# A change to a kernel

A Trainium2 kernel in raw Bass. Each change is traced through the code before it is run; then its result is given, and at the end why.

## The inputs

From the reference program:

~~~python
D_MODEL = 1024
BATCH = 1
SEQ = 512
DEPTH = 1
EPS = 1e-6
D_FF = 2816
N_MOD = 9
GLA_HEADS = 4
GLA_DK = D_MODEL // 2
GLA_DV = D_MODEL
GLA_HK = GLA_DK // GLA_HEADS
GLA_HV = GLA_DV // GLA_HEADS
GLA_RANK = 16
GLA_TAU = 16.0
GLA_CHUNK = 64
FOX_HEADS = 16
FOX_HD = D_MODEL // FOX_HEADS
FOX_W = FOX_HEADS * FOX_HD
Q_BLOCK = 128
SPLITS = (GLA_DK, GLA_DK, GLA_DV, GLA_RANK, GLA_DV, FOX_W, FOX_W, FOX_W, FOX_HEADS, D_MODEL, D_MODEL)
IN_COLS = 2 * GLA_DK + 2 * GLA_DV + GLA_RANK + 3 * FOX_W + FOX_HEADS + 2 * D_MODEL
NSA_HEADS = 8
NSA_GROUPS = 2
NSA_HPG = NSA_HEADS // NSA_GROUPS
NSA_DH = 64
CMP_STRIDE = 16
CMP_LEN = 2 * CMP_STRIDE
CMP_HIDDEN = 128
SEL_BLOCK = 64
SEL_TOPK = 16
WINDOW = 512
NSA_QBLOCK = 64
FORCE_BONUS = 1e4
RET_HEADS = 8
RET_DK = 64
RET_DV = 64
RET_CHUNK = 128
ROPE_BASE = 10000.0
NEG = -1e30
NSA_QW = NSA_HEADS * NSA_DH
NSA_KVW = NSA_GROUPS * NSA_DH
RET_QW = RET_HEADS * RET_DK
RET_VW = RET_HEADS * RET_DV
IN_W = sum(IN_WIDTHS)
def setup_inputs(seed=0):
    out = dict(first_inputs(seed))
    for name, value in second_inputs(seed + 1).items():
        if name != "x":
            out[name + "_2"] = value
    return out
def setup_inputs(seed=0):
    import zlib
    import numpy as np
    out = dict(_drawn_inputs(seed))
    spreads = {}
    factors = {'g_post': 2.71,
     'b_a': 4.386,
     'b_f': 56.464,
     'g_gla': 4.439,
     'ada_b_2': 4.115,
     'norm1_w_2': 6.657,
     'norm2_w_2': 5.734,
     'cmp_k_pe_2': 25.947,
     'cmp_v_pe_2': 38.864,
     'ret_norm_w_2': 27.466,
     'norm3_w_2': 23.212,
     'final_norm_w_2': 8.629}
    for name, (base, spread) in spreads.items():
        noise = np.random.default_rng([zlib.crc32(name.encode()), seed]).standard_normal(out[name].shape)
        drawn = base * np.exp(spread * noise) if base else spread * noise
        out[name] = __import__('jax').numpy.asarray(drawn.astype(out[name].dtype))
    for name, factor in factors.items():
        out[name] = (out[name] * factor).astype(out[name].dtype)
    return out
~~~

## The kernel

This version passes the check below. Parts that the changes do not touch are left out, as marked.

~~~python
from contextlib import ExitStack
import numpy as np
import concourse.bass as bass
from concourse import mybir
ALU = mybir.AluOpType
ACT = mybir.ActivationFunctionType
AX = mybir.AxisListType
F32 = mybir.dt.float32
F32R = mybir.dt.float32r
BF16 = mybir.dt.bfloat16
P = 128
D = 1024
T = 512
# ... lines 14 to 22 left out
NC = T // 16 - 1
LEVELS = (128, 64, 32, 16, 8, 4, 2)
# ... lines 25 to 71 left out
        self.engine, self.sem, self.base, self.k, self.per, self.i = engine, sem, 0, 0, 0, 0
# ... lines 73 to 108 left out
    k, before = turn(c), c
# ... lines 110 to 112 left out
def build(nc, A, stages=STAGES, last=True):
    phases, n_slabs = plan(stages)
    ds = bass.ds
    with ExitStack() as ctx:
        def sem(name):
            return ctx.enter_context(nc.semaphore(name))
        cursor = [nc.sbuf_base + (-nc.sbuf_base) % 64]
        def sb(name, shape, dt=F32):
            size = int(np.prod(shape[1:])) * {BF16: 2}.get(dt, 4)
            if size >= 1024:
                cursor[0] += -cursor[0] % 512
            t = nc.alloc_sbuf_tensor_at(name, shape, dt, offset=cursor[0])
            cursor[0] += size + (-size) % 64
            assert cursor[0] <= nc.sbuf_usable_end, (name, cursor[0] - nc.sbuf_usable_end)
            return t
# ... lines 128 to 143 left out
        cursor[0] = h_at
# ... lines 145 to 158 left out
        ssacc_at = cursor[0]
        ssacc = sb("ssacc", [P, T])
        sq = sb("sq", [P, 2, T])
        rstd_at = cursor[0]
        rstd = sb("rstd", [P, T])
        end = cursor[0]
        fkl = []
        for z, at in enumerate((ssacc_at, rstd_at)):
            cursor[0] = at
            fkl.append(sb(f"fk_lo_{'ab'[z]}", [P, T], F32R))
        cursor[0] = end
# ... lines 170 to 172 left out
        cursor[0] = silu_at
# ... lines 174 to 187 left out
        cursor[0] = shared
# ... lines 189 to 191 left out
        cursor[0] = shared
# ... lines 193 to 198 left out
        cs = sb("cs", [P, T])
# ... lines 200 to 218 left out
        gla_at, cursor[0] = cursor[0], oal_at + (KT - HG) * T * 4
        lax = sb("lax", [P, HG, T])
        cursor[0] = gla_at
# ... lines 222 to 225 left out
        cursor[0] = ob_at
# ... lines 227 to 232 left out
        fneg = (fneg0, sq)
        pb = sb("pb", [P, 4, T])
        pt = sb("pt", [P, 2, TT, T])
        cursor[0] = wa2_at
# ... lines 237 to 241 left out
        cursor[0] = att_at
        mg = sb("mg", [P, KT, T])
        sga1 = sb("sga1", [P, T])
        mt = sb("mt", [P, 2, T])
        cursor[0] = shared
# ... lines 247 to 252 stand in the diff
        orl = sb("or_lo", [P, NP, T], F32R)
        gates_at = cursor[0]
# ... lines 255 to 257 left out
        cursor[0] = gates_at
        w1 = sb("w1", [P, 2, 16, P])
        cursor[0] = m2_at
        kss = [sb(f"ks_{z}", [P, T], F32R) for z in "ab"]
        kws = [sb(f"kw_{z}", [P, T], F32R) for z in "ab"]
        ksl = [sb(f"ks_lo_{z}", [P, T], F32R) for z in "ab"]
        kwl = [sb("kw_lo_a", [P, T], F32R), kwl_b]
# ... lines 265 to 271 stand in the diff
        cmask = sb("cmask", [P, TT, NC])
        cvalid = sb("cvalid", [P, TT])
        loop_at = cursor[0]
# ... lines 275 to 281 left out
        cursor[0] = loop_at
# ... lines 283 to 286 left out
        nnm = sb("nnm", [P, 16])
        nrs = sb("nrs", [P, 16])
        nri = sb("nri", [P, 16])
# ... lines 290 to 296 stand in the diff
        rqkh = sb("rqk_hi", [P, 2, T], F32R)
        rqkl = sb("rqk_lo", [P, 2, T], F32R)
# ... lines 299 to 305 stand in the diff
        rad = sb("rad", [P, 4, T])
# ... lines 307 to 312 stand in the diff
        cursor[0] = m2_at
        mh2 = sb("m2_hi", [P, KT, T], F32R)
        ml2 = sb("m2_lo", [P, KT, T], F32R)
# ... lines 316 to 319 left out
        ST, SC2, TP, OV = (ctx.enter_context(nc.psum_tensor(f"bank{b}", [P, T], F32)) for b in range(4, 8))
        SC = [SC0, SC1]
        TB = [TP, ST]
# ... lines 323 to 332 left out
        def halves(h):
            return slice(HALF * h, HALF * (h + 1))
        def head_at(a):
            return slice(64 * a, 64 * (a + 1))
        def scratch(n):
            return (SC0, OV)[n % 2][:, 0:HALF]
        def squared(t):
            return (SC0, OV)[t % 2][:]
# ... lines 341 to 375 left out
        f_qh, n_kh, n_qh, n_pv = sem("f_qh"), sem("n_kh"), sem("n_qh"), sem("n_pv")
        r_qkh, r_qkl = sem("r_qkh"), sem("r_qkl")
        p_sum, p_hi, p_lo = sem("p_sum"), sem("p_hi"), sem("p_lo")
# ... lines 379 to 389 stand in the diff
        def lin(c, n=0, i=0):
            return c + n * i if n else c
        def stage_of(kind, n):
            return STAGES.index((kind, n))
        heads = {}
        for _, _, m, _ in phases:
            heads[m], heads[m + 1] = SC2, TP
# ... lines 397 to 403 left out
        def _(sp):
            W = A["slabs"]
            def first_slabs(*cs):
                for c in cs:
# ... lines 408 to 427 left out
            for kind, first, _, _ in phases[1:] + [("end", n_slabs, 0, 0)]:
# ... lines 429 to 445 left out
                if kind == "mix1":
                    for dst, name in ((lmask, "lmask"), (segm, "segm")):
                        sp.dma_start(dst[:], A[name]).then_inc(m1_in, 16)
                if kind == "mix2":
                    for dst, name in ((w1, "w1"), (w2, "w2"), (cpe, "cpe"), (causal, "causal"), (cmask, "cmask"), (cvalid, "cvalid")):
                        sp.dma_start(dst[:], A[name]).then_inc(m2_in, 16)
# ... lines 452 to 460 left out
        def _(pool):
            def low(c, n=0, i=0):
                s = slot(c)
                pool.wait_ge(hi_done, lin(order(c, n) + 1, n, i))
                nc.gpsimd.tensor_tensor(wl[s][:], raw[s][:], wh[s][:], ALU.subtract).then_inc(lo_done, 1)
            def h_low(p, half):
                hc, done = halves(half), 16 * p + 8 * half
                for n in range(KT):
                    pool.wait_ge(hh_done, done + n + 1)
                    nc.gpsimd.tensor_tensor(hl[:, n, hc], xr[:, n, hc], hh[:, n, hc], ALU.subtract).then_inc(h_done, 1)
            pool.wait_ge(lo_done, AHEAD + len(ONCE))
            at = AHEAD + len(ONCE)
            for b, (_, first, _, _) in enumerate(phases[1:] + [("end", n_slabs, 0, 0)], 1):
# ... lines 474 to 491 left out
        def _(act):
            chain = Chain(act, act_chain)
            def high(c, n=0, i=0):
# ... lines 495 to 498 left out
                nc.scalar.activation(wh[s][:], raw[s][:], ACT.Copy).then_inc(hi_done, 1)
# ... lines 500 to 510 left out
            def root(dst, src):
                nc.scalar.activation(dst, src, ACT.Sqrt, scale=1.0 / D, bias=epsc[:, 0:1]).then_inc(std_done, 1)
            def std(b, half):
# ... lines 514 to 529 left out
            def out_tiles(b, c, m, per, late=()):
                nxt = c + KT * per
                table(ACT.Sqrt)
                for t in range(PLAIN[b]):
# ... lines 534 to 538 left out
                    if TWO[b]:
# ... lines 540 to 545 left out
                        nc.scalar.activation(squared(t) if t else ssacc[:], src, ACT.Square).then_inc(sq_done, 1)
                        if t < len(late):
                            ada_load(late[t])
                    else:
# ... lines 550 to 552 left out
                        nc.scalar.activation(sq[:, t % 2] if t else ssacc[:], x[:, t], ACT.Square).then_inc(sq_done, 1)
                if per > 1:
                    high(nxt)
            def out_halves(b, c, m, half):
                hc, t0, bk = halves(half), PLAIN[b], acc[(m + PLAIN[b] + half) % 2]
                if not TWO[b]:
# ... lines 559 to 561 left out
                    for t in range(t0, KT):
                        nc.scalar.activation(sq[:, t % 2, hc], x[:, t, hc], ACT.Square).then_inc(sqh_done, 1)
# ... lines 564 to 568 left out
                for t in range(t0, KT):
                    src = bk[:, halves(t - t0)]
                    act.wait_ge(ssadd, SSADD[b] + t - 1)
                    nc.scalar.activation(sq[:, t % 2, hc], src, ACT.Square).then_inc(sqh_done, 1)
# ... lines 573 to 635 left out
            def leave(dst, m, func=ACT.Copy, **kw):
                nc.scalar.activation(dst, bank(m)[:], func, **kw).then_inc(acc_free[m % 2], 1)
            def leave_turned(dst, m):
# ... lines 639 to 641 left out
                nc.scalar.activation(out[:, :, 1], src[:, :, 1, ::-1], ACT.Copy).then_inc(acc_free[m % 2], 1)
            def mix1(c, m, _):
                act.wait_ge(slab_done, c)
                step(c, ahead=False)
                nc.scalar.activation(nar[:], bank(m)[0:48, :], ACT.Copy).then_inc(acc_free[m % 2], 1)
# ... lines 647 to 649 left out
                def logits(h):
                    act.wait_ge(la_ready, h + 1)
                    b = COLS["b_a"] + h
                    nc.scalar.activation(lax[:, h], (SC0, SC1, OV, ST)[h][:], ACT.Identity, bias=cols[:, b:b + 1]).then_inc(la_x, 1)
# ... lines 654 to 722 left out
            def gla_exponentials(i, levels=range(len(LEVELS))):
# ... lines 724 to 731 left out
                for t in range(TT):
                    tile_cs = cs[:, P * t:P * (t + 1)]
                    ins = nc.scalar.activation(ek[:, P * t:P * (t + 1)], tile_cs[:, ::-1] if t % 2 else tile_cs, ACT.Exp, scale=-1.0,
                                               bias=cs[:, P * t + P - 1:P * t + P])
# ... lines 736 to 747 left out
            def gla_head(c, m, i, ahead, values=(0, 1)):
# ... lines 749 to 755 left out
                nc.scalar.activation(ac0[:], SC2[:], ACT.Copy).then_inc(g_cross_out, 1)
                act.wait_ge(g_cross, 2 * i + 2)
                nc.scalar.activation(ac1[:], ST[:, 0:2 * P], ACT.Copy).then_inc(g_cross_out, 1)
# ... lines 759 to 763 left out
                nc.scalar.activation(osq[:, 0], OV[:], ACT.Square).then_inc(g_osq, 1)
                nc.scalar.activation(osq[:, 1], TP[:], ACT.Square).then_inc(g_osq, 1)
# ... lines 766 to 778 left out
                for e in range(2):
                    act.wait_ge(g_gated, 2 * i + e + 1)
                    nc.scalar.activation(oah[:, ds(2 * i + e, 1)].rearrange("p a t -> p (a t)"), og[:, e], ACT.Copy)\
# ... lines 782 to 790 left out
            def fox_step(c, m, z, i, u):
                step(c + z, 4, i)
                if z == 0:
                    for a in range(2):
                        ins = nc.scalar.activation(fqs[a][head_at(a), u], acc[m % 2][head_at(a)], ACT.Copy, scale=0.125)
                    ins.then_inc(f_qh, 1)
                elif z == 1:
                    for a in range(2):
                        nc.scalar.activation(fks[a][head_at(a), u], acc[(m + 1) % 2][head_at(a)], ACT.Copy)
                    for a in range(2):
                        ins = nc.scalar.activation(fks[a][head_at(1 - a), u], acc[(m + 1) % 2][head_at(a)], ACT.Copy)
# ... lines 802 to 807 left out
            def fox_pair(c, m, i, u, slabs):
# ... lines 809 to 813 left out
                def turned(j):
                    a, t = j % 2, j // 2
                    act.wait_ge(f_t, 8 * i + j + 1)
                    nc.scalar.activation(pt[:, a, 0:t + 1, P * t:P * (t + 1)],
                                         TB[a][:, 0:P * (t + 1)].rearrange("p (k q) -> p k q", q=P), ACT.Copy).then_inc(f_te, 1)
# ... lines 819 to 840 left out
                nc.scalar.activation(obh[:, ds(i, 1)].rearrange("p a t -> p (a t)"), OV[:], ACT.Copy).then_inc(f_hi, 1)
            def mix2(c, m, _):
                for u, dst in enumerate((craw[:, 0], craw[:, 1], kss, vst[:, 0], kws, vst[:, 1])):
                    step(c + u, ahead=u > 0)
                    if u in (2, 4):
                        for a in range(2):
                            ins = nc.scalar.activation(dst[a][head_at(a)], acc[(m + u) % 2][head_at(a)], ACT.Copy)
                        ins.then_inc(n_kh, 1)
                    else:
                        leave(dst, m + u)
                    if u in (3, 5):
                        act.wait_ge(n_kh, (u - 1) // 2)
                        for a in range(2):
                            keys = (kss, kws)[u // 4][a]
                            nc.scalar.activation(keys[head_at(1 - a)], keys[head_at(a)], ACT.Copy)
                step(c + 6)
                nc.scalar.activation(gt24[:], acc[(m + 6) % 2][0:24, :], ACT.Sigmoid).then_inc(acc_free[(m + 6) % 2], 1)
                for kv in range(2):
                    act.wait_ge(n_hid, kv + 1)
                    nc.scalar.activation(chid[:, kv, :, 0:NC], (SC0, SC2)[kv][:, 0:2 * NC].rearrange("p (g n) -> p g n", g=2), ACT.Silu)\
                        .then_inc(n_act, 1)
                act.wait_ge(n_cw, 1)
# ... lines 863 to 869 stand in the diff
                nsa_query(m)
                with act.Fori(0, NP - 1) as i:
                    nsa_pair(c, m, i, 4)
                nsa_pair(c, m, NP - 1, 3)
# ... lines 874 to 880 stand in the diff
                    ret_step(c, m, z, 0)
                ret_rounded(0)
                ret_step(c, m, 3, 0)
# ... lines 884 to 894 left out
                for j in range(KT):
# ... lines 896 to 899 left out
                    nc.scalar.activation(mh2[:, j], mt2[:, j % 2], ACT.Copy).then_inc(q_hi, 1)
# ... lines 901 to 904 left out
            def nsa_query(m):
                nc.scalar.activation(nq[:], acc[m % 2][:], ACT.Copy, scale=0.125).then_inc(n_qh, 1)
                for a in range(2):
                    ins = nc.scalar.activation(nqs[a][head_at(a)], acc[m % 2][head_at(a)], ACT.Copy, scale=0.125)
                ins.then_inc(n_qh, 1)
            def nsa_pair(c, m, i, slabs):
# ... lines 911 to 915 left out
                def turned(j):
# ... lines 917 to 920 left out
                    nc.scalar.activation(npt[:, j % 2, 0:t + 1, P * t:P * (t + 1)],
                                         TB[j % 2][:, 0:P * (t + 1)].rearrange("p (k q) -> p k q", q=P), ACT.Copy).then_inc(n_te, 1)
                act.wait_ge(n_cd, i + 1)
                nc.scalar.activation(cb[:, :, 0:NC], cb[:, :, 0:NC], ACT.Exp).then_inc(n_ce, 1)
                for b in range(8 + 1):
# ... lines 926 to 931 left out
                        turned(2 * b - 2)
                    if b:
# ... lines 934 to 940 stand in the diff
                        leave(sga2[:, ds(2 * i + u, 1)].rearrange("p a t -> p (a t)"), m + 1 + u)
                    if b == (7 if slabs == 4 else 6):
# ... lines 943 to 950 left out
                nc.scalar.activation(onh[:, ds(i, 1)].rearrange("p a t -> p (a t)"), OV[:], ACT.Copy).then_inc(n_hi, 1)
            def decays(i):
                return A["rdec"][ds(2 * i, 2)].rearrange("a p t -> p a t")
            def ret_step(c, m, z, i):
# ... lines 955 to 958 left out
                elif z < 3:
                    act.wait_ge(r_qk, 2 * i)
                    src, scale = acc[(m + z) % 2], (1.0, 0.125)[z - 1]
                    nc.scalar.activation(rqr[:, z - 1], src[:], ACT.Copy, scale=scale)
                    for at in range(0, P, 32):
                        turn_at = at + (32 if at % 64 == 0 else -32)
                        ins = nc.scalar.activation(rtmp[at:at + 32, z - 1], src[turn_at:turn_at + 32], ACT.Copy,
# ... lines 966 to 969 left out
            def ret_rounded(i):
                for z in range(2):
                    act.wait_ge(r_qk, 2 * i + z + 1)
                    nc.scalar.activation(rqkh[:, z], rqk[:, z], ACT.Copy).then_inc(r_qkh, 1)
            def ret_high(i):
                act.wait_ge(r_g, i + 1)
                nc.scalar.activation(orh[:, ds(i, 1)].rearrange("p a t -> p (a t)"), rout[:], ACT.Copy).then_inc(r_hi, 1)
            def ret_pair(c, m, i, last_pair, behind):
# ... lines 978 to 983 left out
                among(0)
                if not last_pair:
# ... lines 986 to 991 stand in the diff
                nc.scalar.activation(ro[:], OV[:], ACT.Copy).then_inc(r_ro, 1)
                among(1)
                act.wait_ge(r_var, i + 1)
                nc.scalar.activation(rstd[:], TP[:], ACT.Sqrt, bias=epsc[:, 0:1]).then_inc(r_std, 1)
# ... lines 996 to 1005 left out
            for n in range(0, KT, 2):
                act.wait_ge(x_in[n // 2], 16)
                nc.scalar.activation(y[:, n], x[:, n], ACT.Square).then_inc(sx_done, 1)
            act.wait_ge(x_std, 1)
            nc.scalar.activation(silu_c[:, 0, 0:T], SC0, ACT.Copy)
            nc.scalar.activation(silu_c[:, 0, T:D], OV[:], ACT.Copy).then_inc(silu_c_done, 1)
# ... lines 1012 to 1016 left out
            nc.scalar.activation(rstd[:], SC1, ACT.Copy).then_inc(x_std, 1)
            high(1)
            for n in range(KT):
# ... lines 1020 to 1025 left out
                nc.scalar.activation((SC0, OV)[n % 2][:], xr[:, n], ACT.Identity, bias=bias, scale=scale).then_inc(u_done, 2)
# ... lines 1027 to 1036 left out
        def _(dve):
# ... lines 1038 to 1060 left out
            def norm_h(p, half, ev, rows):
# ... lines 1062 to 1067 left out
                for pair in range(0, KT, 2):
# ... lines 1069 to 1072 left out
                    for n in (pair, pair + 1):
                        dve.wait_ge(hh_done, done + n + 1)
                        V.scalar_tensor_tensor(hl[:, n, hc], scratch(n), mod[:, b, 24 * v + n:24 * v + n + 1], hh[:, n, hc],
                                               ALU.add, ALU.subtract).then_inc(h_done, 1)
# ... lines 1077 to 1129 left out
            def out_tiles(b, c, m, per, pieces=()):
# ... lines 1131 to 1134 left out
                for t in range(PLAIN[b]):
# ... lines 1136 to 1155 left out
                    if t:
# ... lines 1157 to 1159 left out
                        V.tensor_tensor(ssacc[:], ssacc[:], sq[:, t % 2], ALU.add).then_inc(ssadd, 1)
# ... lines 1161 to 1200 left out
            def ffn(c, m, f):
                def unit(c, m, n, i, j, pieces, b):
# ... lines 1203 to 1212 left out
                    V.tensor_tensor(act_l[:, ds(j, 1)].rearrange("p a t -> p (a t)"), prod[:],
                                    act_h[:, ds(j, 1)].rearrange("p a t -> p (a t)"), ALU.subtract).then_inc(prodlo, 1)
# ... lines 1215 to 1233 left out
            def mix1(c, m, _):
# ... lines 1235 to 1285 left out
                with dve.Fori(0, KT // 2) as i:
                    for u in range(2):
# ... lines 1288 to 1297 left out
                        V.tensor_tensor(flat(oal), mt[:, u], flat(oah), ALU.subtract).then_inc(p_lo, 1)
# ... lines 1299 to 1302 left out
            def gla_distances(i):
# ... lines 1304 to 1308 left out
                for l, b in enumerate(LEVELS):
# ... lines 1310 to 1315 left out
                    V.tensor_tensor(keys[:, :, :, h:], ref[:, :, n:][:, :, ::-1].to_broadcast([P, 2, n, h]),
                                    cv[:, :, n:, :h][:, :, ::-1, ::-1], ALU.subtract).then_inc(g_lev_diff, 1)
            def gla_head(c, m, i, ahead, then=()):
# ... lines 1319 to 1334 left out
                def values():
                    for e in range(2):
                        dve.wait_ge(g_vT, 2 * i + e + 1)
                        V.tensor_copy(vtok[:, :, P * e:P * (e + 1)], (TP, OV)[e][:].rearrange("p (k q) -> p k q", q=P)).then_inc(g_vtok, 1)
# ... lines 1339 to 1355 left out
                for w in range(2):
                    own = ident[:, ::-1] if w else ident[:]
                    ins = V.tensor_tensor(adiag[:].rearrange("p (u w) q -> p u w q", w=2)[:, :, w],
                                          SC0.rearrange("p (u w q) -> p u w q", w=2, q=P)[:, :, w],
                                          own.rearrange("p (o q) -> p o q", o=1).to_broadcast([P, 2, P]), ALU.mult)
# ... lines 1361 to 1387 left out
                for e in range(2):
                    ins = V.scalar_tensor_tensor(og[:, e], (OV, TP)[e][:], cols[:, gain + e:gain + e + 1], rstd[:], ALU.mult, ALU.mult)
# ... lines 1390 to 1396 left out
            def gla_low(i):
                dve.wait_ge(g_gated, 2 * i + 2)
                for e in range(2):
                    dve.wait_ge(g_hi, 2 * i + e + 1)
                    j = ds(2 * i + e, 1)
                    V.tensor_tensor(oal[:, j].rearrange("p a t -> p (a t)"), og[:, e],
                                    oah[:, j].rearrange("p a t -> p (a t)"), ALU.subtract).then_inc(g_lo, 1)
            def fox_low(m, z, i, u):
                dve.wait_ge(f_qh, 2 * i + z + 1)
                if z == 0:
                    for a in range(2):
                        ins = V.scalar_tensor_tensor(fqs[a][head_at(1 - a), u], acc[m % 2][head_at(a)], 0.125,
                                                     fqs[a][head_at(a), u], ALU.mult, ALU.subtract)
                    ins.then_inc(acc_free[m % 2], 1)
                else:
                    for a in range(2):
                        ins = V.tensor_tensor(fkl[a][head_at(a)], acc[(m + 1) % 2][head_at(a)], fks[a][head_at(a), u], ALU.subtract)
                    ins.then_inc(acc_free[(m + 1) % 2], 1)
            def fox_pair(m, i, u, ahead):
                dve.wait_ge(fneg_in, 16 * i + 16)
                dve.wait_ge(m1_in, 48)
                for t in range(TT):
# ... lines 1419 to 1437 left out
                    if t == 0:
                        dve.wait_ge(f_vT, i + 1)
                        V.tensor_copy(fvtok[:], SC2[:].rearrange("p (k q) -> p k q", q=P)).then_inc(f_vtok, 1)
# ... lines 1441 to 1444 left out
                V.tensor_tensor(obl[:, j].rearrange("p a t -> p (a t)"), OV[:], obh[:, j].rearrange("p a t -> p (a t)"),
                                ALU.subtract).then_inc(f_lo, 1)
            def mix2(c, m, _):
                dve.wait_ge(n_kh, 1)
                for a in range(2):
                    ins = V.tensor_tensor(ksl[a][head_at(a)], bank(m + 2)[head_at(a)], kss[a][head_at(a)], ALU.subtract)
# ... lines 1451 to 1457 stand in the diff
                for kv in range(2):
                    tile_evacuated(dve, m + kv)
# ... lines 1460 to 1466 left out
                for a in range(2):
                    ins = V.tensor_tensor(kwl[a][head_at(a)], acc[m % 2][head_at(a)], kws[a][head_at(a)], ALU.subtract)
                ins.then_inc(acc_free[m % 2], 1)
                for z, dst in enumerate((vstok, vwtok)):
                    dve.wait_ge(n_vT, z + 1)
                    V.tensor_copy(dst[:], SC[z][:].rearrange("p (k q) -> p k q", q=P)).then_inc(n_vtok, 1)
# ... lines 1473 to 1478 stand in the diff
                with dve.Fori(0, NP - 1) as i:
                    chain.enter(i, NSA_LINKS)
                    nsa_pair(c, m, i, True)
                chain.leave(NP - 1)
# ... lines 1483 to 1488 stand in the diff
                ret_low(0)
                ret_pair(c, m, 0, True, False)
# ... lines 1491 to 1504 left out
                def mixed_low(j):
                    dve.wait_ge(q_sum, j + 1)
                    dve.wait_ge(q_hi, j + 1)
                    V.tensor_tensor(ml2[:, j], mt2[:, j % 2], mh2[:, j], ALU.subtract).then_inc(q_lo, 1)
# ... lines 1509 to 1526 left out
            def nsa_low(m, i):
                dve.wait_ge(n_qh, 2 * i + 2)
                for a in range(2):
                    ins = V.scalar_tensor_tensor(nqs[a][head_at(1 - a)], acc[m % 2][head_at(a)], 0.125, nqs[a][head_at(a)],
                                                 ALU.mult, ALU.subtract)
                ins.then_inc(acc_free[m % 2], 1)
            def nsa_pair(c, m, i, ahead):
# ... lines 1534 to 1541 left out
                dve.wait_ge(n_cs, i + 1)
                dve.wait_ge(n_ct, i)
                for a in range(2):
                    ins = V.tensor_tensor(cb[:].rearrange("p (t a) j -> p t a j", a=2)[:, :, a, 0:NC],
                                          (SC2, TP)[a][:, 0:32 * TT].rearrange("p (t j) -> p t j", j=32)[:, :, 0:NC], cmask[:], ALU.add)
                chain.link(ins)
                chain.link(V.tensor_reduce(cm[:], valid, AX.X, ALU.max))
                V.tensor_tensor(valid, valid, per_score(cm[:]), ALU.subtract).then_inc(n_cd, 1)
                for b in range(8):
                    t = b % 4
                    w = P * (t + 1)
                    for a in range(2):
                        n = 2 * b + a
                        dve.wait_ge(n_s, 16 * i + n + 1)
                        if n >= 4:
                            dve.wait_ge(n_t, 16 * i + n - 3)
                        holds_waits(n)
# ... lines 1559 to 1564 stand in the diff
                        chain.link(V.reciprocal(nri[:, n:n + 1], nrs[:, n:n + 1]))
                        V.tensor_scalar(npb[:, n % 4, 0:w], npb[:, n % 4, 0:w], nri[:, n:n + 1],
                                        gcur[:, a, 1 + b // 4, t:t + 1], ALU.mult, ALU.mult).then_inc(n_p, 1)
                    if b == 0:
                        dve.wait_ge(n_ce, i + 1)
# ... lines 1570 to 1575 left out
                        V.tensor_tensor(valid, valid, per_score(csum[:]), ALU.mult).then_inc(n_cp, 1)
# ... lines 1577 to 1580 left out
                V.tensor_tensor(onl[:, j].rearrange("p a t -> p (a t)"), OV[:], onh[:, j].rearrange("p a t -> p (a t)"),
                                ALU.subtract).then_inc(n_lo, 1)
            def ret_values(i):
                dve.wait_ge(r_vT, i + 1)
                heads_of = SC2[:].rearrange("p (j d) -> p j d", d=64)
# ... lines 1586 to 1589 left out
            def ret_turned(z, m, i, per=0, at=0):
                tile_evacuated(dve, m + z + 1, per, at)
                V.tensor_tensor(rtmp[:, z], rtmp[:, z], rsin[:], ALU.mult)
                chain.link(V.tensor_tensor(rqk[:, z], rqr[:, z], rcos[:], ALU.mult))
                V.tensor_tensor(rqk[:, z], rqk[:, z], rtmp[:, z], ALU.add).then_inc(r_qk, 1)
            def ret_low(i):
                for z in range(2):
                    dve.wait_ge(r_qkh, 2 * i + z + 1)
                    V.tensor_tensor(rqkl[:, z], rqk[:, z], rqkh[:, z], ALU.subtract).then_inc(r_qkl, 1)
            def ret_gain(i):
                V.tensor_copy(rw[:], cols[:, ds(i + COLS["ret_norm"], 1)])
            def ret_inverse(i, parts):
                dve.wait_ge(r_std, i + 1)
# ... lines 1603 to 1606 left out
            def ret_out(m, i):
                chain.link(V.scalar_tensor_tensor(rout[:], ro[:], rw[:, 0:1], rstd[:], ALU.mult, ALU.mult))
                tile_evacuated(dve, m + 3, 4, i)
                V.tensor_tensor(rout[:], rout[:], rsg[:, ds(i, 1)].rearrange("p a t -> p (a t)"), ALU.mult).then_inc(r_g, 1)
                dve.wait_ge(r_g, i + 1)
                dve.wait_ge(r_hi, i + 1)
                j = ds(i, 1)
                V.tensor_tensor(orl[:, j].rearrange("p a t -> p (a t)"), rout[:], orh[:, j].rearrange("p a t -> p (a t)"),
                                ALU.subtract).then_inc(r_lo, 1)
            def ret_pair(c, m, i, ahead, behind):
# ... lines 1617 to 1619 left out
                for n in range(8):
# ... lines 1621 to 1623 left out
                        dve.wait_ge(r_pv, 8 * i + n - 3)
                    V.tensor_tensor(rad[:, n % 4, 0:w], SC[n % 2][:, 0:w], rdec[:, n % 2, 0:w], ALU.mult).then_inc(r_ad, 1)
                    if behind and n in (1, 3, 5):
# ... lines 1627 to 1632 stand in the diff
                    ret_turned(1, m + 4, i + 1, 4, i)
                    ret_low(i + 1)
            V.memset(ones[:, 0:1], 1.0)
# ... lines 1636 to 1648 left out
            def low(c):
                dve.wait_ge(hi_done, c + 1)
                V.tensor_tensor(wl[c][:], raw[c][:], wh[c][:], ALU.subtract).then_inc(lo_done, 1)
            def scaled_x(n):
                V.tensor_tensor(xr[:, n], x[:, n], rstd[:], ALU.mult).then_inc(xr_done, 1)
            def h_low(n):
                dve.wait_ge(u_done, 2 * n + 2)
                dve.wait_ge(hh_done, 2 * n + 2)
                V.tensor_tensor(hl[:, n], (SC0, OV)[n % 2][:], hh[:, n], ALU.subtract).then_inc(h_done, 2)
# ... lines 1658 to 1712 left out
        def _(pe):
# ... lines 1714 to 1717 left out
            def slab(c, out, xh, xl, n=0, i=0, tiles=range(KT), first=True, end=True, signal=slab_done, wait=True,
# ... lines 1719 to 1722 left out
                for j, k in enumerate(tiles):
# ... lines 1724 to 1728 left out
                    ins = MM(out, wl[s][:, k], a, start=False, stop=end and j == len(tiles) - 1)
# ... lines 1730 to 1733 left out
            def sum_plain(b, half):
                t0, at = HALF * half, sums_at(half)
                pe.wait_ge(ssadd, SSADD[b] + PLAIN[b])
                for t in range(2):
                    for q, a in enumerate((ssacc, yyacc, xyacc)):
                        MM(at[:, 3 * t + q:3 * t + q + 1], a[:, t0 + P * t:t0 + P * (t + 1)], ones[:, 0:1],
                           start=t == 0 and q == 0, stop=False, skip_group_check=True)
            def sum_split(b, half):
                t0, at = HALF * half, sums_at(half)
                pe.wait_ge(half_summed, 2 * (b - 1) + half + 1)
                for t in range(2):
                    tokens = slice(t0 + P * t, t0 + P * (t + 1))
                    for n in range(PLAIN[b], KT):
                        MM(at[:, 3 * t:3 * t + 2], sq[:, n % 2, tokens], one_s[:, n], start=False, stop=n == KT - 1,
                           skip_group_check=True)
                        ins = MM(at[:, 3 * t + 2:3 * t + 3], xr[:, n, tokens], ones[:, 0:1], start=False, stop=n == KT - 1,
                                 skip_group_check=True)
                ins.then_inc(s_sum, 1)
            def sum_out(b, half):
# ... lines 1753 to 1755 left out
                src = [ssacc] + [sq[:, (PLAIN[b] + z) % 2] for z in range(SPLIT[b])]
# ... lines 1757 to 1924 left out
            def gla_head(c, m, i):
# ... lines 1926 to 1952 left out
                for g in range(GROUPS - 1):
                    for _ in range(3 if i else 2):
                        next(filler)
                    own = range(2 * g, min(2 * g + 2, len(LEVELS)))
                    pe.wait_ge(g_lev_ready, len(LEVELS) * i + own[-1] + 1)
# ... lines 1958 to 1970 left out
                MM(SC2[:, 3 * P:4 * P], kp[:, 2 * P:3 * P], qp[:, 3 * P:4 * P], start=True, stop=True).then_inc(g_cross, 1)
# ... lines 1972 to 1977 left out
                for e in range(2):
# ... lines 1979 to 1987 left out
                    MM(out[:, 3 * P:4 * P], v(3), adiag[:, 3], start=False, stop=True, skip_group_check=True).then_inc(g_o, 1)
# ... lines 1989 to 2001 left out
            def fox_pair(c, m, i, u, slabs, fills=FOX_FILL, beyond=()):
# ... lines 2003 to 2016 left out
                for t in range(TT + 1):
# ... lines 2018 to 2028 left out
                    else:
                        tile_evacuated(pe, m + 2, 4, i)
                        for k in range(TT):
                            ins = nc.tensor.transpose(SC2[:, P * k:P * (k + 1)], fv[:, P * k:P * (k + 1)], ident[:])
# ... lines 2033 to 2037 left out
                for k in range(TT):
                    for a in range(2):
                        ins = MM(OV[64 * a:64 * (a + 1), P * k:T], fvtok[:, k, 64 * a:64 * (a + 1)], pt[:, a, k, P * k:T],
                                 start=k == 0, stop=k == TT - 1, skip_group_check=True)
# ... lines 2042 to 2046 left out
            def mix2(c, m, _):
# ... lines 2048 to 2052 left out
                for kv in range(2):
                    pe.wait_ge(n_pe, 4 * (kv + 1))
                    for l in range(16):
                        ins = MM((SC0, SC2)[kv][:, 0:2 * NC].rearrange("p (g n) -> p g n", g=2), w1[:, kv, l],
# ... lines 2057 to 2059 left out
                slab(c + 7, acc[(m + 7) % 2][:], *of(hh, hl), tiles=range(4), end=False, signal=None)
# ... lines 2061 to 2064 left out
                MM(OV[0:64, 0:64], chid[:, 1].rearrange("p g n -> p (g n)"), w2[:, 1], start=True, stop=True).then_inc(n_cw, 1)
# ... lines 2066 to 2072 left out
                for t in range(TT):
                    ins = nc.tensor.transpose(SC2[:, 24 * t:24 * (t + 1)], gt24[:, P * t:P * (t + 1)], ident[0:24, 0:24])
                ins.then_inc(n_vT, 1)
                c, m = c + 7, m + 7
                pe.wait_ge(n_kc, 2)
# ... lines 2078 to 2088 left out
                with pe.Fori(0, KT // 4) as i:
                    for u in range(4):
# ... lines 2091 to 2094 left out
                        slab(c + u, acc[(t + 1) % 2][:], *of(orh, orl, -NP), 4, i, range(NP, 2 * NP), wait=False,
                             fresh=(r_lo, -NP))
                c, m = c + KT, m + 2 * KT
                out_tiles(5, c, m, 1, mh2, ml2, (q_lo, 0))
            def nsa_pair(c, m, i, slabs, fills=NSA_FILL, beyond=()):
# ... lines 2100 to 2103 left out
                def half(a):
                    return slice(64 * a, 64 * (a + 1))
# ... lines 2106 to 2113 left out
                def values(br):
                    pe.wait_ge(n_te, 16 * i + 8 * br + 8)
                    for k in range(TT):
                        for a in range(2):
                            ins = MM(OV[half(a), P * k:T], (vstok, vwtok)[br][:, k, half(a)], npt[:, a, k, P * k:T],
                                     start=False, stop=br == 1 and k == TT - 1, skip_group_check=True)
                    ins.then_inc((n_pv, n_o)[br], 1)
                for b in range(8 + 1):
                    fill(fills[b])
                    if b == 0:
                        pe.wait_ge(n_vtok, 3)
                        pe.wait_ge(n_qh, 2 * i + 1)
                        for t in range(TT):
                            for a in range(2):
                                ins = MM((SC2, TP)[a][:, 32 * t:32 * t + NC], nq[half(a), P * t:P * (t + 1)], kct[half(a), 0:NC], start=True, stop=True)
                        ins.then_inc(n_cs, 1)
# ... lines 2130 to 2142 left out
                    if b == 2:
                        pe.wait_ge(n_cp, i + 1)
# ... lines 2145 to 2147 left out
                    if b == 2:
                        for t in range(TT):
                            ins = nc.tensor.transpose(SC2[0:64, P * t:P * (t + 1)], cb[:, 2 * t:2 * t + 2].rearrange("p a j -> p (a j)"),
# ... lines 2151 to 2159 stand in the diff
            def ret_values(m, i, per=0, at=0):
                tile_evacuated(pe, m, per, at)
                for t in range(TT):
                    ins = nc.tensor.transpose(SC2[:, P * t:P * (t + 1)], rvt[:, P * t:P * (t + 1)], ident[:])
                ins.then_inc(r_vT, 1)
            def ret_pair(c, m, i, slabs):
# ... lines 2166 to 2173 left out
                for s in range(TT + 1):
# ... lines 2175 to 2177 left out
                    if s < TT:
                        for z, (k, q) in enumerate(((rqkh, rqkh), (rqkh, rqkl), (rqkl, rqkh))):
                            for a in range(2):
                                h = slice(64 * a, 64 * (a + 1))
# ... lines 2182 to 2184 left out
                    if s >= 1:
                        j = s - 1
                        for a in range(2):
                            h = slice(64 * a, 64 * (a + 1))
                            MM(OV[h, P * j:T], rvtok[:, j, h], rad[:, (2 * j + a) % 4, 0:T - P * j], start=j == 0, stop=j == TT - 1,
# ... lines 2190 to 2197 stand in the diff
            pe.wait_ge(ready, 1)
            def keep_on(n):
                for _ in range(n):
                    MM(TP[:, 0:P], ones[:], ones[:], start=True, stop=True)
# ... lines 2202 to 2204 left out
            for j in range(KT):
                ins = MM((SC0, OV)[j // 4][:, P * (j % 4):P * (j % 4 + 1)], c_cols[:, j:j + 1].to_broadcast([P, P]), ident[:],
# ... lines 2207 to 2209 left out
            for z, n in enumerate((3, 5, 7)):
                pe.wait_ge(x_sum, z + 1)
                for t in range(TT):
                    ins = MM(ST[:, t:t + 1], y[:, n, P * t:P * (t + 1)], ones[:, 0:1], start=z == 0 and t == 0, stop=z == 2,
                             skip_group_check=True)
# ... lines 2215 to 2241 left out
    both = np.stack([gu[:FT], gu[FT:]], 1).reshape(-1, P, KT, P)
# ... lines 2243 to 2278 left out
def _constants():
# ... lines 2280 to 2290 left out
    end = (np.arange(NC) * 16 + 31)[None, None, :]
    c["cmask"] = np.where(end <= t, 0, NEG).astype(f)
# ... lines 2293 to 2295 left out
    c["rcos"], c["rsin"] = np.cos(ang).astype(f), np.sin(ang).astype(f)
    c["rblk"] = np.kron(np.eye(2), np.full((64, 64), 1 / 64)).astype(f)
# ... lines 2298 to 2343 left out
~~~

## The check

Each version is built for the chip and then run in the instruction-level simulator with its race detector on. The run must end, and the outputs must be finite and agree with the reference within bounds. A version can fail by a data race, a semaphore race, a deadlock, NaN or inf, wrong values, a read of memory that it has not written, or a refusal by the build. The simulator fills memory that was never written with NaN and refuses most reads of bytes that still belong to an earlier tile. The race detector takes semaphore waits and drains, with what follows from them, as order. Queue order serves between TensorE's matmuls and transposes, except in the row-tile case below; on another engine it does not order a compute instruction's write after an earlier compute instruction's read, whatever the distance. It also counts as data races, when nothing orders them, two engines on one PSUM bank and 32-partition quadrant, reads included; two matmuls from different row tiles of one tiling mode into one bank and quadrant; and two Pool instructions in which different Q7 cores both read or both write the same 16 partitions, the cores being counted from each operand's start partition. A wait on an engine's compute instruction covers its earlier compute instructions. Most reads of SBUF or PSUM bytes last written under another tensor's name are refused, padding included.

## Change 1, to the kernel above

~~~diff
--- before.py
+++ after.py
@@ -247,6 +247,12 @@
         end, cursor[0] = cursor[0], ssacc_at
         kwl_b = sb("kw_lo_b", [P, T], F32R)
         cursor[0] = end
+        end, cursor[0] = cursor[0], rstd_at
+        ctl = sb("ct_lo", [P, T], F32R)
+        cursor[0] = end
+        end, cursor[0] = cursor[0], ssacc_at
+        rsql = sb("rsq_lo", [P, T], F32R)
+        cursor[0] = end
         onh = sb("on_hi", [P, NP, T], F32R)
         onl = sb("on_lo", [P, NP, T], F32R)
         orh = sb("or_hi", [P, NP, T], F32R)
@@ -265,7 +271,7 @@
         vstok = sb("vstok", [P, TT, P])
         vwtok = sb("vwtok", [P, TT, P])
         kct = sb("kct", [P, 32])
-        vctok = sb("vctok", [64, P])
+        vcs = sb("vc_s", [P, P], F32R)
         gtok = sb("gtok", [P, TT, 24])
         gcur = sb("gcur", [P, 2, 3, TT])
         causal = sb("causal", [P, T])
@@ -290,7 +296,7 @@
         cb = sb("cb", [P, 2 * TT, 32])
         cm = sb("cm", [P, 2 * TT])
         csum = sb("csum", [P, 2 * TT])
-        ct = sb("ct", [64, T])
+        cth = sb("ct_hi", [P, T], F32R)
         cursor[0] = m2_at
         rqr = sb("rqr", [P, 2, T])
         rqk = sb("rqk", [P, 2, T])
@@ -299,7 +305,8 @@
         rtmp = sb("rtmp", [P, 2, T])
         rcos = sb("rcos", [P, T])
         rsin = sb("rsin", [P, T])
-        rblk = sb("rblk", [P, P])
+        rblk0 = sb("rblk0", [P, P])
+        rblk = sb("rblk", [P, P], F32R)
         rvt = sb("rvt", [P, T])
         rvtok = sb("rvtok", [P, TT, P])
         rdec = sb("rdec", [P, 2, T])
@@ -307,6 +314,7 @@
         rsg = sb("rsg", [P, NP, T])
         ro = sb("ro", [P, T])
         rsq = sb("rsq", [P, T])
+        rsqh = sb("rsq_hi", [P, T], F32R)
         rout = sb("rout", [P, T])
         rw = sb("rw", [P, 1])
         rmean = sb("rmean", [P, 2 * TT])
@@ -379,11 +387,11 @@
         f_gate, q_gate = sem("f_gate"), sem("q_gate")
         m2_in, n_pe, n_hid, n_act = sem("m2_in"), sem("n_pe"), sem("n_hid"), sem("n_act")
         n_cw, n_kc, n_vT, n_vtok = sem("n_cw"), sem("n_kc"), sem("n_vT"), sem("n_vtok")
-        n_cs, n_cd, n_ce, n_cp, n_ct, n_cte = (sem(f"n_{z}") for z in ("cs", "cd", "ce", "cp", "ct", "cte"))
+        n_cs, n_cd, n_ce, n_cp, n_ct, n_cte, n_ctl = (sem(f"n_{z}") for z in ("cs", "cd", "ce", "cp", "ct", "cte", "ctl"))
         n_s, n_sm, n_e, n_p, n_t, n_te, n_o, n_hi, n_lo = (sem(f"n_{z}") for z in ("s", "sm", "e", "p", "t", "te", "o", "hi", "lo"))
         r_in, r_dec, r_qk, r_vT, r_vtok = (sem(f"r_{z}") for z in ("in", "dec", "qk", "vT", "vtok"))
         r_s, r_ad, r_pv, r_ro = (sem(f"r_{z}") for z in ("s", "ad", "pv", "ro"))
-        r_sq, r_var, r_std, r_g, r_hi, r_lo = (sem(f"r_{z}") for z in ("sq", "var", "std", "g", "hi", "lo"))
+        r_sq, r_sql, r_var, r_std, r_g, r_hi, r_lo = (sem(f"r_{z}") for z in ("sq", "sql", "var", "std", "g", "hi", "lo"))
         q_half = sem("q_half")
         q_sum, q_hi, q_lo = sem("q_sum"), sem("q_hi"), sem("q_lo")
         out_sent = [sem("out_sent0"), sem("out_sent1")]
@@ -863,7 +871,7 @@
                 nc.scalar.activation(kct[:, 0:NC], ST[:, 0:NC], ACT.Copy).then_inc(n_kc, 1)
                 act.wait_ge(n_cw, 2)
                 for g in range(2):
-                    ins = nc.scalar.activation(vctok[32 * g:32 * g + 32, 64 * g:64 * (g + 1)], OV[32 * g:32 * g + 32, 0:64], ACT.Copy)
+                    ins = nc.scalar.activation(vcs[32 * g:32 * g + 32, 64 * g:64 * (g + 1)], OV[32 * g:32 * g + 32, 0:64], ACT.Copy)
                 ins.then_inc(n_kc, 1)
                 c, m = c + 7, m + 7
                 step(c)
@@ -874,7 +882,7 @@
                 c, m = c + 4 * NP, m + 4 * NP
                 act.wait_ge(n_lo, NP)
                 ret_step(c, m, 0, 0)
-                for dst, name in ((rcos, "rcos"), (rsin, "rsin"), (rblk, "rblk")):
+                for dst, name in ((rcos, "rcos"), (rsin, "rsin"), (rblk0, "rblk")):
                     act.dma_start(dst[:], A[name]).then_inc(r_in, 16)
                 act.dma_start(rdec[:], decays(0)).then_inc(r_dec, 16)
                 for z in range(1, 3):
@@ -934,7 +942,8 @@
                         turned(2 * b - 1)
                     if b == 2:
                         act.wait_ge(n_ct, i + 1)
-                        nc.scalar.activation(ct[:], SC2[0:64, :], ACT.Copy).then_inc(n_cte, 1)
+                        nc.scalar.activation(cth[0:64], SC2[0:64, :], ACT.Copy).then_inc(n_cte, 1)
+                        nc.scalar.activation(cth[64:128], SC2[0:64, :], ACT.Copy).then_inc(n_cte, 1)
                     if b in (2, 4):
                         u = b // 4
                         step(c + 1 + u, 4, i)
@@ -986,6 +995,7 @@
                     act.wait_ge(r_ad, 8 * i + 8)
                     act.dma_start(rdec[:], decays(i + 1)).then_inc(r_dec, 16)
                 act.wait_ge(r_pv, 8 * i + 8)
+                nc.scalar.activation(rsqh[:], OV[:], ACT.Square)
                 nc.scalar.activation(rsq[:], OV[:], ACT.Square).then_inc(r_sq, 1)
                 if behind:
                     ret_high(i - 1)
@@ -1451,7 +1461,8 @@
                 ins.then_inc(acc_free[m % 2], 1)
                 dve.wait_ge(m2_in, 96)
                 V.memset(chid[:], 0.0)
-                V.memset(vctok[:], 0.0)
+                V.memset(vcs.bitcast(F32)[:], 0.0)
+                V.memset(ctl.bitcast(F32)[64:128], 0.0)
                 for a in range(2):
                     V.memset(ksl[a].bitcast(F32)[head_at(1 - a)], 0.0)
                     V.memset(kwl[a].bitcast(F32)[head_at(1 - a)], 0.0)
@@ -1473,6 +1484,10 @@
                 dve.wait_ge(n_vT, 3)
                 V.tensor_copy(gtok[:], SC2[:, 0:24 * TT].rearrange("p (t j) -> p t j", j=24)).then_inc(n_vtok, 1)
                 dve.wait_ge(n_vtok, 3)
+                dve.wait_ge(n_kc, 2)
+                for g in range(2):
+                    own, cut = slice(32 * g, 32 * g + 32), slice(64 * g, 64 * (g + 1))
+                    V.tensor_tensor(vcs[64 + 32 * g:96 + 32 * g, cut], OV[own, 0:64], vcs[own, cut], ALU.subtract)
                 chain.link(V.memset(cb[:], 0.0))
                 c, m = c + 7, m + 7
                 nsa_low(m, 0)
@@ -1483,6 +1498,7 @@
                 nsa_pair(c, m, NP - 1, False)
                 c, m = c + 4 * NP, m + 4 * NP
                 dve.wait_ge(r_in, 48)
+                V.tensor_copy(rblk[:], rblk0[:])
                 ret_values(0)
                 ret_turned(0, m, 0)
                 ret_turned(1, m, 0)
@@ -1559,6 +1575,9 @@
                         V.tensor_tensor_reduce(out=npb[:, n % 4, 0:w], in0=SC[a][:, 0:w], in1=causal[:, T - w:T],
                                                scale=-1.0, scalar=3e38, op0=ALU.add, op1=ALU.min,
                                                accum_out=nnm[:, n:n + 1]).then_inc(n_sm, 1)
+                    if b == 3:
+                        dve.wait_ge(n_cte, 2 * i + 2)
+                        V.tensor_tensor(ctl[0:64], SC2[0:64, :], cth[0:64], ALU.subtract).then_inc(n_ctl, 1)
                     for a in range(2):
                         n = 2 * b + a
                         dve.wait_ge(n_e, 16 * i + n + 1)
@@ -1627,6 +1646,8 @@
                         ret_inverse(i - 1, {1: (0, 1), 3: (2,), 5: (3,)}[n])
                 if behind:
                     ret_out(m, i - 1)
+                dve.wait_ge(r_sq, i + 1)
+                V.tensor_tensor(rsql[:], rsq[:], rsqh[:], ALU.subtract).then_inc(r_sql, 1)
                 if ahead:
                     ret_values(i + 1)
                     ret_turned(0, m + 4, i + 1, 4, i)
@@ -2151,9 +2172,12 @@
                                                       ident[:])
                         ins.then_inc(n_ct, 1)
                     if b == 3:
-                        pe.wait_ge(n_cte, i + 1)
+                        pe.wait_ge(n_cte, 2 * i + 2)
                         pe.wait_ge(n_lo, i)
-                        MM(OV[:], vctok[:], ct[:], start=True, stop=False, skip_group_check=True)
+                        MM(OV[:], vcs[:], cth[:], start=True, stop=False, skip_group_check=True)
+                    if b == 4:
+                        pe.wait_ge(n_ctl, i + 1)
+                        MM(OV[:], vcs[:], ctl[:], start=False, stop=False, skip_group_check=True)
                 fill(fills[9])
                 values(1)
                 fill(KT)
@@ -2190,8 +2214,9 @@
                                skip_group_check=True).then_inc(r_pv, 1)
                 fill(3)
                 pe.wait_ge(r_in, 48)
-                pe.wait_ge(r_sq, i + 1)
-                MM(TP[:], rblk[:], rsq[:], start=True, stop=True).then_inc(r_var, 1)
+                pe.wait_ge(r_sql, i + 1)
+                MM(TP[:], rblk[:], rsqh[:], start=True, stop=False)
+                MM(TP[:], rblk[:], rsql[:], start=False, stop=True).then_inc(r_var, 1)
                 if slabs == 4:
                     ret_values(m + 4, i + 1, 4, i)
                 fill(8 * slabs)
~~~

### Trace

1. The hunks in order:
   - SBUF: `ctl` at `rstd_at`, `rsql` at `ssacc_at`.
   - `vctok` [64,P] becomes `vcs` [P,P] F32R.
   - `ct` [64,T] becomes `cth` [P,T] F32R.
   - `rblk0` (fp32) is added and `rblk` becomes F32R; `rsqh` is new.
   - Semaphores `n_ctl` and `r_sql` are new.
   - ACT: the compressed values go to `vcs`; the DMA goes to `rblk0`; two `cth` copies each raise `n_cte`; a Square goes to `rsqh`.
   - DVE: memsets of `vcs` and `ctl[64:128]`; low halves into `vcs[64:128]`; a copy to `rblk`; `ctl[0:64]` from SC2; `rsql`.
   - PE: waits at `n_cte` 2i+2; a second OV matmul at b == 4; a two-matmul group in TP behind `r_sql`.

2. Space. Per partition, `vcs` keeps 512 bytes and `cth` keeps 2048, since only the partition count grows. `ctl` and `rsql` take 2048 each at borrowed addresses, with the cursor restored. The retention region grows by 512 for the extra `rblk` and 2048 for `rsqh`, before alignment. The total depends on left-out lines and cannot be formed; 2.5 KiB is small.

3. Is the algebra of the compressed values right? `vcs` rows 0–63 hold the rounded values and rows 64–127 the remainders, block-diagonal with zeros elsewhere. `cth` holds the rounded ct in both halves, so `MM(OV[:], vcs[:], cth[:])` gives hi·hi + lo·hi. `ctl` holds the remainder in 0–63 and zero in 64–127, which adds hi·lo. Only lo·lo is lost. The row copy for g=1 is 96:128, from `OV[32:64]` minus `vcs[32:64, 64:128]`; the indices agree.

4. Who writes `vcs`, and in what order? The DVE memset comes early in mix2. ACT writes after `n_cw` 2, which follows PE's `n_pe` waits, met by DVE instructions later than the `vcs` memset. DVE then runs `dve.wait_ge(n_kc, 2)`, the increment after ACT's last `vcs` write, so both the OV bank and the rows are free of ACT. The new subtractions carry no semaphore. PE first reads `vcs` at b == 3, after `pe.wait_ge(n_cp, i + 1)` at b == 2. That increment is from a later DVE instruction, and a wait covers earlier ones. The same wait orders the DVE reads of OV before PE's `start=True` into OV. Each subtraction has one PSUM input and one SBUF input, as the Trainium skill's PSUM page requires (at most one from PSUM), and 32-partition starts.

5. Can the `n_kc` wait cycle? ACT's second `n_kc` needs only `n_cw` 2 from PE, whose matmul stands before the transposes that raise `n_vT` 3. DVE has already passed `n_vT` 3. No cycle.

6. `n_cte` counts. ACT adds two per pair: pair 0 ends at 2, a middle pair i=1 at 4, the last (i=3) at 8. The waits at 2i+2 are 2, 4, 8. The increments come from one engine, and both copies are complete at the waited value. The second copy moves partitions 0–63 to 64–127, 64 wide, on start 64.

7. Does SC2 stay intact for DVE at b == 3? PE wrote it at b == 2 under `n_ct`. Between b == 2 and b == 4 the printed PE writes go to TP/ST turns, OV, SC and the accumulators. DVE reads SC2 only after both ACT reads (`n_cte`), so ACT and DVE never share the bank. PE waits `n_ctl` i+1 at b == 4, before the next pair's `n_cs` matmuls or `ret_values` can write SC2. That closes both the hazard and the last trip.

8. Deadlock at b == 3: DVE has issued its `n_sm` for n=6,7, then waits for `n_cte`. ACT raises it in b == 2 after `n_ct`, which needs `n_cp` from DVE's b == 0. PE's own wait is later than its transposes. ACT's b == 2 work needs DVE results of blocks before b == 3 only. Nothing points backwards.

9. Reuse of `cth` and `ctl` in the next pair. ACT rewrites `cth` after `n_ct` i+2, a PE instruction after both matmuls of pair i, and after `n_cp` i+2, later than DVE's read of `cth`. DVE rewrites `ctl` after `n_cte` 2i+4, which follows that same `n_ct`. Ordered.

10. OV grouping: b == 3 starts, b == 4 adds, and `values(0)` waits `n_te` 16i+8, a count that turned tile 7 meets. Could `values(0)` come before b == 4? The group has been started at b == 3 over all columns and quadrants, so the b == 4 matmul adds in either order; the stop flag is in `values(1)`, later.

11. Aliasing at `rstd_at`: the memset `ctl[64:128]` follows `n_kh` 1, so earlier projections have run, and they needed the whole normalised h. The same kind of borrow exists at `ssacc_at` for `kwl_b`. ACT next writes `rstd` in `ret_pair` after `r_var`, with PE's `ctl` reads long before it in PE order. PE reads `ctl[64:128]` under the name `ct_lo`, written by DVE before `n_ctl`.

12. Aliasing at `ssacc_at`: `rsql` overwrites `kwl_b` in retention pair 0, after `r_sq` 1, hence after PE's retention matmuls and all its NSA scores. ACT writes `ssacc` later in `out_tiles`, after it has waited for every `r_var`.

13. `rblk`: the DMA fills `rblk0` after `n_lo` NP; DVE waits `r_in` 48 before the copy. PE reads `rblk` behind `r_sql`, which covers the earlier copy. 1/64 is exact after rounding.

14. `rsqh`, `rsq`: ACT writes both after `r_pv` 8i+8; `r_sq` on the second covers the first. DVE subtracts after `r_sq` i+1. Pair i+1 rewrites them after `r_pv` 8i+16, which follows PE's variance matmuls of pair i and, through `r_ad`, DVE's subtraction. The same chain lets DVE overwrite `rsql`.

15. Retention cycle? DVE's order is `ret_out(m, i - 1)`, then `r_sq` i+1. `ret_out` needs `r_hi` i from `ret_high(i - 1)`, which ACT runs after raising `r_sq`, and which needs `r_g` i, raised earlier inside `ret_out`. PE waits `r_sql` where it had waited `r_sq`, so the slabs ACT needs in `among(0)` are issued as before. For the first pair `behind` is false and DVE waits only for `r_sq` 1; for the last, no slabs follow. All trips move.

16. Forecast: no fault is found in the printed lines. The riskiest new access is DVE's read of SC2 at b == 3, closed by `pe.wait_ge(n_ctl, i + 1)`. What remains open is the space total and the unseen users of the borrowed addresses. The version is expected to pass.

Verdict before the run: it passes the check (chance of passing: 82 in 100).

### Result

The version passed the check.

## Why change 1 passed

A near version failed with a data race:

~~~text
PsumBankConflict: PSUM bank conflict (core 0): DVE READ(bank5) and the earlier Activation READ(bank5) both use PSUM bank 5, partitions 0-31, and nothing orders them: the earlier instruction is Activation instruction #1125 and engine DVE is only synchronized with Activation instructions through #1124.
Prior Instruction I-3003 : ACT Activation out=[dt.float32r@ct_hi_186_set+32768:[[512, 64], [1, 512]]] in=[dt.float32@bank5_set:[[512, 64], [1, 512]], 0, 1, 0] func=ActivationFunctionType.Copy  update:S[n_cte]++1
[cut]
~~~

From that version to this one:

~~~diff
--- before.py
+++ after.py
@@ -1577,5 +1577,5 @@
                                                accum_out=nnm[:, n:n + 1]).then_inc(n_sm, 1)
                     if b == 3:
-                        dve.wait_ge(n_cte, 2 * i + 1)
+                        dve.wait_ge(n_cte, 2 * i + 2)
                         V.tensor_tensor(ctl[0:64], SC2[0:64, :], cth[0:64], ALU.subtract).then_inc(n_ctl, 1)
                     for a in range(2):
~~~

The easiest place to break is SC2, which is bank 5 in the list `ST, SC2, TP, OV` over banks 4 to 7. At b == 2 ACT reads `SC2[0:64, :]` twice, into `cth[0:64]` and then `cth[64:128]`, and each copy raises `n_cte` by one. At b == 3 DVE reads the same bank and partitions to form `ctl[0:64]`.

`dve.wait_ge(n_cte, 2 * i + 2)` keeps it right, because the count 2i+2 is met only once the second copy is done. The subtraction uses only `cth[0:64]`, so the first copy alone would satisfy the data.

The near version differs only in waiting for `2 * i + 1`. Its message names an Activation copy writing `ct_hi` at +32768, which is 64 rows of 512 and so the second copy, against a DVE read of bank 5. DVE was synchronized only through Activation #1124, and the copy is #1125.

The deciding rule, from the check, the message and the Trainium skill's PSUM page, is that two engines on one bank and quadrant must be ordered, even for two reads. PE's next write to SC2 is held back separately by `pe.wait_ge(n_ctl, i + 1)`. What the near version does on a chip is not run.

The trace in hindsight. Step 7 decided it: "DVE reads SC2 only after both ACT reads", with step 6's counts of 2, 4 and 8 behind it.

Step 16 is false where it says the b == 3 read is "closed by `pe.wait_ge(n_ctl, i + 1)`". That wait orders only PE after the read; the ACT conflict that the near run shows is closed by `dve.wait_ge(n_cte, 2 * i + 2)`.

The other counts hold on a recount: `n_ct` i+2, `n_cte` 2i+4, `r_pv` 8i+16, and 2.5 KiB of growth before alignment.

The pass settles the space total and, for the simulator only, the unseen users of the borrowed addresses. Step 7's list of PE writes rested partly on left-out lines, and step 15's "for the last, no slabs follow" is false: in the last pair too, `fill(8 * slabs)` issues slab matmuls after the variance matmuls.

To carry over. When one engine's PSUM evacuation is split into two instructions on one bank and quadrant and another engine then reads there, check that the reader's wait covers the last of the two, even if its data needs only the first.
